# A change to a kernel

A Trainium2 kernel in raw Bass. Each change is traced through the code before it is run; then its result is given, and at the end why.

## The inputs

From the reference program:

~~~python
D_MODEL = 1024
BATCH = 1
SEQ = 1024
DEPTH = 1
MIX_WIDTH = D_MODEL
HEAD_DIM = 64
ATT_WIDTH = MIX_WIDTH // 2
ATT_HEADS = ATT_WIDTH // HEAD_DIM
IDX_HEADS = 4
IDX_DIM = HEAD_DIM
TOPK_MAX = 256
Q_BLOCK = 128
ROPE_THETA = 10000.0
INDEXER_SCALE = (IDX_HEADS ** -0.5) * (IDX_DIM ** -0.5)
SSD_WIDTH = MIX_WIDTH - ATT_WIDTH
SSD_HEAD_DIM = 64
SSD_HEADS = SSD_WIDTH // SSD_HEAD_DIM
SSD_GROUPS = 2
D_STATE = 64
CONV_WIDTH = 4
CONV_CH = SSD_WIDTH + 2 * SSD_GROUPS * D_STATE
CHUNK = 128
N_GROUPS_MOE = 4
EXPERTS_PER_GROUP = 4
N_EXPERTS = N_GROUPS_MOE * EXPERTS_PER_GROUP
TOP_K_IN_GROUP = 2
EXPERT_FF = 256
ALPHA = (2 * DEPTH) ** 0.25
BETA = (8 * DEPTH) ** -0.25
LN_EPS = 1e-5
IN_SPLIT_SIZES = (ATT_WIDTH, HEAD_DIM, HEAD_DIM, IDX_HEADS * IDX_DIM, IDX_DIM, IDX_HEADS, SSD_WIDTH, CONV_CH, SSD_HEADS)
IN_WIDTH = sum(IN_SPLIT_SIZES)
IN_SPLIT_POINTS = tuple(int(v) for v in np.cumsum(IN_SPLIT_SIZES)[:-1])
DEPTH_2 = 2
GRID_W = 64
NA_WIN_H = 8
NA_WIN_W = 16
def setup_inputs(seed=0):
    out = dict(first_inputs(seed))
    for name, value in second_inputs(seed + 1).items():
        if name != "x":
            out[name + "_2"] = value
    return out
def setup_inputs(seed=0):
    import zlib
    import numpy as np
    out = dict(_drawn_inputs(seed))
    spreads = {}
    factors = {'b_route_group': 5.802, 'b_route_expert': 5.144, 'swa_sink_2': 8.0, 'mla_q_norm_2': 2.681}
    for name, (base, spread) in spreads.items():
        noise = np.random.default_rng([zlib.crc32(name.encode()), seed]).standard_normal(out[name].shape)
        drawn = base * np.exp(spread * noise) if base else spread * noise
        out[name] = jnp.asarray(drawn.astype(out[name].dtype))
    for name, factor in factors.items():
        out[name] = (out[name] * factor).astype(out[name].dtype)
    return out
~~~

## The kernel

This version passes the check below. Parts that the changes do not touch are left out, as marked.

~~~python
from contextlib import ExitStack
import numpy as np
import concourse.bass as bass
from concourse import mybir
F32 = mybir.dt.float32
F32R = mybir.dt.float32r
U32 = mybir.dt.uint32
U16 = mybir.dt.uint16
I16 = mybir.dt.int16
BF16 = mybir.dt.bfloat16
ALU = mybir.AluOpType
ACT = mybir.ActivationFunctionType
AX = mybir.AxisListType
P = 128
S = 1024
D = 1024
T = S // P
KD = D // P
HALF = 512
BANK = 512
HEADS = 8
HD = 64
# ... lines 23 to 25 left out
SSD_HEADS = 8
# ... lines 27 to 39 left out
GRID_W = 64
GRID_H = S // GRID_W
NA_HEADS = 4
NA_H = 8
NA_W = 16
# ... lines 45 to 51 left out
QUERY_CHUNKS = (0, 1, 4, 5, 6)
# ... lines 53 to 60 left out
        self.before = None
# ... lines 62 to 73 left out
        self.book = book
        self.drain = drain
        self.names = names + (("moved",) if meanwhile else ())
        self.meanwhile = meanwhile
    def __enter__(self):
        book = self.book
# ... lines 80 to 84 left out
        block = self.opened.enter_context(nc.Block(no_gpsimd_drain=not self.drain))
        old = runs_of(book.before.sems) if book.before else []
        @block.sync
        def _(sp):
            for some in old:
                sp.sem_clear(some)
            for to, what in self.meanwhile:
                sp.dma_start(to, what).then_inc(self.sems[-1], 16)
        self.block = block
# ... lines 94 to 99 left out
            def _(sp):
                sp.wait_ge(self.sems[-1], 16 * len(self.meanwhile))
# ... lines 102 to 104 left out
        self.book.before = self
# ... lines 106 to 109 left out
    def step(self, ins):
        ins.then_inc(self.sem, 1)
        self.n += 1
        self.eng.wait_ge(self.sem, self.n)
def tile(t, size=P):
    return slice(t * size, (t + 1) * size)
def spread(ap, shape):
    return ap.unsqueeze(len(shape) - 1).broadcast_to(shape)
def turn(book, ps, ident, rows, turned, width, gain=None, meanwhile=()):
# ... lines 119 to 123 left out
        def _(pe):
            for g, (c, h) in enumerate(groups):
                if g >= 8:
                    if g % 2:
                        pe.wait_ge(by_dve, g // 2 - 3)
                    else:
                        pe.wait_ge(by_act, g // 2 - 3)
                for j in range(4):
                    t = 4 * h + j
                    last = nc.tensor.transpose(ps[:, g % 8, tile(j)], rows[:, t, tile(c)], ident[:, :])
                last.then_inc(full, 1)
        @block.scalar
        def _(act):
            for g, (c, h) in enumerate(groups):
                if g % 2 == 0:
                    act.wait_ge(full, g + 1)
                    out = turned[:, c, tile(h, HALF)]
                    if gain is None:
                        nc.scalar.activation(out, ps[:, g % 8, :], ACT.Copy).then_inc(by_act, 1)
                    else:
                        nc.scalar.activation(out, ps[:, g % 8, :], ACT.Copy, scale=gain[:, c:c + 1]).then_inc(by_act, 1)
        @block.vector
        def _(dve):
            for g, (c, h) in enumerate(groups):
                if g % 2 == 1:
                    dve.wait_ge(full, g + 1)
                    out = turned[:, c, tile(h, HALF)]
                    if gain is None:
                        nc.vector.tensor_copy(out, ps[:, g % 8, :]).then_inc(by_dve, 1)
                    else:
                        nc.vector.tensor_scalar(out, ps[:, g % 8, :], gain[:, c:c + 1], None,
                                                ALU.mult).then_inc(by_dve, 1)
def turn_split(book, ps, ident, rows, high, low, width, gain=None):
    nc = book.nc
    groups = [(c, h) for c in range(width // P) for h in range(2)]
    with Stage(book, "turned_full", "high_ready", "low_ready") as (block, full, high_ready, low_ready):
        @block.tensor
        def _(pe):
            for g, (c, h) in enumerate(groups):
                if g >= 8:
                    pe.wait_ge(low_ready, g - 7)
                for j in range(4):
                    last = nc.tensor.transpose(ps[:, g % 8, tile(j)], rows[:, 4 * h + j, tile(c)], ident[:, :])
                last.then_inc(full, 1)
        @block.scalar
        def _(act):
            for g, (c, h) in enumerate(groups):
                act.wait_ge(full, g + 1)
                out = high[:, c, tile(h, HALF)]
                if gain is None:
                    nc.scalar.activation(out, ps[:, g % 8, :], ACT.Copy).then_inc(high_ready, 1)
                else:
                    nc.scalar.activation(out, ps[:, g % 8, :], ACT.Copy, scale=gain[:, c:c + 1]).then_inc(high_ready, 1)
        @block.vector
        def _(dve):
            for g, (c, h) in enumerate(groups):
                dve.wait_ge(high_ready, g + 1)
                out = low[:, c, tile(h, HALF)]
                top = high[:, c, tile(h, HALF)].bitcast(F32)
                if gain is None:
                    nc.vector.tensor_tensor(out, ps[:, g % 8, :], top, ALU.subtract).then_inc(low_ready, 1)
                else:
                    nc.vector.scalar_tensor_tensor(out=out, in0=ps[:, g % 8, :], scalar=gain[:, c:c + 1], in1=top,
                                                   op0=ALU.mult, op1=ALU.subtract).then_inc(low_ready, 1)
def split_products(nc, out, pairs, halfway=None):
    terms = [t for lh, ll, rh, rl in pairs for t in ((lh, rh), (lh, rl), (ll, rh))]
# ... lines 190 to 192 left out
        last = nc.tensor.matmul(out, left, right, start=(n == 0), stop=(n == len(terms) - 1))
    return last
def keep_busy(nc, out, ident, turns):
    for _ in range(turns):
# ... lines 197 to 203 stand in the diff
    halves = [(pair["keys"] + BANK - 1) // BANK for pair in pairs]
    half_first = [sum(halves[:p]) for p in range(N)]
    chunks = [pair["keys"] // P for pair in pairs]
# ... lines 207 to 209 left out
    start = [widest - pair["keys"] for pair in pairs]
    sinks = [pair["sink"] for pair in pairs[:PLACES]]
# ... lines 212 to 218 left out
    with ExitStack() as ctx, Stage(
# ... lines 220 to 223 left out
        sb = lambda name, shape: ctx.enter_context(nc.sbuf_tensor(f"{name}{book.count}", shape, F32))
# ... lines 225 to 238 left out
            def _(sp):
                for to, what in transfers:
                    sp.dma_start(to, what).then_inc(loaded, 16)
# ... lines 242 to 298 left out
        def _(act):
            def exponential(p, i):
# ... lines 301 to 310 left out
                nc.scalar.activation(probs[:, p % 2, i, cols], logits[:, p % PLACES, i, cols], ACT.Exp, scale=scale,
                                     bias=less[:, p % 4, i:i + 1],
# ... lines 313 to 340 left out
        def _(dve):
# ... lines 342 to 375 left out
            def write(p):
# ... lines 377 to 382 left out
                nc.vector.tensor_tensor(pair["out"].rearrange("p (h d) -> p h d", d=HD),
                                        ps[:, 7, tile(p % 2)].rearrange("p (h d) -> p h d", d=HD),
                                        spread(over[:, p % 2, :], [P, 2, HD]), ALU.mult).then_inc(written, 1)
            if any(s is not None for s in sinks):
                for n, sink in enumerate(sinks):
                    nc.vector.tensor_scalar(logits[:, n, :, widest:widest + 1].rearrange("p i o -> p (i o)"), sink,
                                            1.0 / scale, None, ALU.mult)
# ... lines 390 to 393 left out
            maxima(1)
            for p in range(N):
# ... lines 396 to 401 stand in the diff
            write(N - 2)
            write(N - 1)
def attend_latent(book, ps, ident, q, k, v, mix, scale, meanwhile):
    nc = book.nc
    H, PAIRS = MLA_HEADS, MLA_HEADS // 2
    N = T * H
    with ExitStack() as ctx, Stage(
# ... lines 409 to 412 left out
        sb = lambda name, shape: ctx.enter_context(nc.sbuf_tensor(f"{name}{book.count}", shape, F32))
# ... lines 414 to 536 left out
                                   "turned_full", "first_cos", "cos_done", "sin_done", "rotated") as (block, *sems):
# ... lines 538 to 540 left out
        sb = lambda name, shape: ctx.enter_context(nc.sbuf_tensor(name, shape, F32))
# ... lines 542 to 546 left out
        def _(sp):
            for k in range(KD):
                sp.dma_start(wt[:, k, :, :], A["w_turned_index"][:, k]).then_inc(slab_in[k], 16)
                sp.dma_start(xt[:, k, :], A["xt"][tile(k), :]).then_inc(slab_in[k], 16)
            sp.dma_start(wr[:, :, :], A["w_rows_small"]).then_inc(w_rows_in, 16)
            for to, what in ((turner[:, :], A["turner64"]), (cos, halves(A["cos64"])), (sin, halves(A["sin64"]))):
                sp.dma_start(to, what).then_inc(tables_in, 16)
# ... lines 554 to 582 left out
        def _(pool):
            pool.wait_ge(tables_in, 48)
            for m in range(1, M):
                pool.wait_ge(kept, 2 * m + 2)
                nc.gpsimd.tensor_tensor(halves(by_cos[:, m, :]), halves(raw[:, INDEX_CHUNKS[m], :]), cos,
                                        ALU.mult).then_inc(cos_done, 1)
        @block.scalar
        def _(act):
            for m in range(M):
                for h in range(2):
                    act.wait_ge(full, 2 * m + h + 1)
                    nc.scalar.activation(raw[:, INDEX_CHUNKS[m], tile(h, HALF)], ps[:, 2 * m + h, :],
                                         ACT.Copy).then_inc(kept, 1)
            for t in range(T):
                act.wait_ge(small_full, t + 1)
                nc.scalar.activation(small[:, t, :], ps[:, 6 + t % 2, 0:SMALL], ACT.Copy).then_inc(small_read, 1)
# ... lines 599 to 617 left out
def choose_keys(book, ps, A, xt, raw, small, xbc, z, masks, moff, spare, turner, cos, sin, meanwhile):
# ... lines 619 to 637 left out
    with ExitStack() as ctx, Stage(book, "causal_in", "w_in0", "w_in1", "w_in2", "w_z_in", "edge_zero", "projected",
# ... lines 639 to 645 left out
        sb = lambda name, shape: ctx.enter_context(nc.sbuf_tensor(name, shape, F32))
# ... lines 647 to 684 left out
        def _(pool):
            nc.gpsimd.memset(xbc[:, :, 0:CONV - 1], 0.0).then_inc(edge_zero, 1)
            for n in range(ROTATED):
                pool.wait_ge(kept, kept_of[n])
                if n >= 1:
                    pool.wait_ge(rotated, n)
                nc.gpsimd.tensor_tensor(halves(by_cos), halves(raw[:, OTHER_CHUNKS[n], :]), cos,
                                        ALU.mult).then_inc(cos_done, 1)
# ... lines 693 to 741 left out
        def _(act):
# ... lines 743 to 748 left out
            def count(keys, edges, into):
                for n in range(NA):
                    width = score[ND + n].shape[1]
                    ins = nc.scalar.activation(over[:, n * S:n * S + width], keys[n], ACT.Sign,
                                               bias=edges[:, n:n + 1], accum_out=into[:, n:n + 1])
                chain.step(ins)
            def search(keys, edges, wanted, bits):
                for b in range(bits - 1, -1, -1):
                    count(keys, edges, signs)
                    for n in range(NA):
                        ins = nc.scalar.activation(taken[:, n:n + 1], signs[:, n:n + 1], ACT.Sign,
                                                   bias=wanted[:, n:n + 1])
                    chain.step(ins)
                    for n in range(NA):
                        ins = nc.scalar.activation(edges[:, n:n + 1], taken[:, n:n + 1], ACT.Identity,
                                                   bias=edges[:, n:n + 1], scale=-(2.0 ** (b - 1)))
# ... lines 765 to 786 left out
            for n in range(NA):
                ins = nc.scalar.activation(wanted_low[:, n:n + 1], signs[:, n:n + 1], ACT.Identity,
                                           bias=wanted_low[:, n:n + 1])
# ... lines 790 to 802 left out
        def _(dve):
# ... lines 804 to 902 left out
            for n, sc in enumerate(score):
# ... lines 904 to 922 left out
                                                          op0=ALU.is_le, op1=ALU.mult))
                chain.step(nc.vector.tensor_tensor(above, above, equal, ALU.add))
# ... lines 925 to 937 stand in the diff
        u3 = sb("u3", [P, T, H])
        adt = sb("adt", [P, T, H])
        cum = sb("cum", [P, T, H])
        less_cum = sb("less_cum", [P, T, H])
        grown = sb("grown", [P, T, H])
# ... lines 943 to 952 stand in the diff
                for g in range(T * 2):
                    t, part = divmod(g, 2)
                    if g >= 6:
                        pe.wait_ge(read, g - 5)
# ... lines 957 to 960 left out
                pe.wait_ge(adt_ready, 1)
                nc.tensor.matmul(ps[:, 6, 0:T * H], upto[:, :], adt[:, :, :].rearrange("p t h -> p (t h)"),
# ... lines 963 to 968 stand in the diff
                act.wait_ge(exp_x, 1)
                nc.scalar.activation(u1[:, :, :], u1[:, :, :], ACT.Exp, scale=-1.0).then_inc(exp_a, 1)
                act.wait_ge(one_more, 1)
                nc.scalar.activation(u3[:, :, :], u2[:, :, :], ACT.Ln).then_inc(logged, 1)
                for g in range(T * 2):
                    t, part = divmod(g, 2)
                    act.wait_ge(full, g + 1)
                    w = HALF if part == 0 else P
                    nc.scalar.activation(xs[:, t, part * HALF:part * HALF + w], ps[:, g % 6, 0:w],
                                         ACT.Copy).then_inc(read, 1)
                act.wait_ge(cum_read, 1)
                nc.scalar.activation(grown[:, :, :], cum[:, :, :], ACT.Exp).then_inc(fades, 1)
                nc.scalar.activation(fade[:, :, :], u1[:, :, :], ACT.Exp).then_inc(fades, 1)
                nc.scalar.activation(last_fade[:, :, :], u2[:, :, :], ACT.Exp).then_inc(fades, 1)
            @block.vector
            def _(dve):
                chain = Chain(dve, steps)
                over = bias[:, :].unsqueeze(1).broadcast_to([P, T, H])
                chain.step(nc.vector.tensor_tensor(dt[:, :, :], raw_dt, over, ALU.add))
                chain.step(nc.vector.tensor_scalar(u1[:, :, :], dt[:, :, :], -1.0, None, ALU.mult))
                nc.vector.tensor_tensor(u1[:, :, :], u1[:, :, :], dt[:, :, :], ALU.max).then_inc(exp_x, 1)
                dve.wait_ge(exp_a, 2)
                nc.vector.tensor_scalar(u2[:, :, :], u1[:, :, :], 1.0, None, ALU.add).then_inc(one_more, 1)
                dve.wait_ge(one_more, 1)
                dve.wait_ge(logged, 1)
# ... lines 994 to 1002 left out
                rate = a_log[:, :].unsqueeze(1).broadcast_to([P, T, H])
                chain.step(nc.vector.tensor_tensor(adt[:, :, :], dt[:, :, :], rate, ALU.mult))
                nc.vector.tensor_scalar(adt[:, :, :], adt[:, :, :], -1.0, None, ALU.mult).then_inc(adt_ready, 1)
                dve.wait_ge(cum_full, 2)
                cums = ps[:, 6, 0:T * H].rearrange("p (t h) -> p t h", t=T)
                lasts = ps[:, 7, 0:T * H].rearrange("p (t h) -> p t h", t=T)
                chain.step(nc.vector.tensor_copy(cum[:, :, :], cums))
# ... lines 1010 to 1023 stand in the diff
            xdec = sb("xdec", [P, 2, H * HD])
            state = sb("state", [P, G * HD])
            state_new = sb("state_new", [P, G * HD])
            fade_pair = sb("fade_pair", [P, T, G])
            skipped = sb("skipped", [P, 2, H * HD])
            yo = sb("yo", [P, H * HD])
            junk = sb("junk2_ssd", [P, 2, HALF])
# ... lines 1031 to 1044 stand in the diff
                    if c >= 1:
                        pe.wait_ge(pairs_ready, 2 * c)
                    for g in range(2):
                        half = slice(g * STATE, (g + 1) * STATE)
# ... lines 1049 to 1056 stand in the diff
                        inside(c + 1)
                    pe.wait_ge(x_ready, c + 1)
                    if c >= 1:
# ... lines 1060 to 1072 left out
                    pe.wait_ge(pairs_ready, 2 * c + 2)
                    for h in range(H):
                        last = nc.tensor.matmul(ps[:, 4, h * HD:(h + 1) * HD], pairs[:, c % 2, h, :],
                                                xdt[:, c % 2, h * HD:(h + 1) * HD], start=True, stop=True,
                                                skip_group_check=True)
                    last.then_inc(inner_full, 1)
# ... lines 1079 to 1082 left out
            def _(act):
                def square(c):
                    act.wait_ge(gated, c + 1)
# ... lines 1086 to 1089 left out
                for c in range(T):
                    act.wait_ge(spans_full, c + 1)
                    if c >= 1:
                        act.wait_ge(pairs_ready, 2 * c)
                    for h in range(H):
                        ins = nc.scalar.activation(spans[:, h, :], ps[:, h // 4, tile(h % 4)], ACT.Exp,
                                                   bias=less_cum[:, c, h:h + 1])
                    ins.then_inc(spans_ready, 1)
# ... lines 1098 to 1101 left out
                act.wait_ge(means, 1)
                nc.scalar.activation(root[:, :], ss[:, :], ACT.Sqrt).then_inc(roots, 1)
            @block.gpsimd
# ... lines 1105 to 1110 stand in the diff
                        .then_inc(decayed, 1)
                pool.wait_ge(decayed, 2)
                for c in range(T):
                    if c >= 2:
                        pool.wait_ge(inner_full, c - 1)
                        pool.wait_ge(y_ready, c - 1)
                    nc.gpsimd.tensor_tensor(heads(xdt[:, c % 2, :]), heads(xs[:, c, 0:HALF]),
                                            spread(dt[:, c, :], [P, H, HD]), ALU.mult).then_inc(pool_steps, 1)
                    pool.wait_ge(pool_steps, c + 1)
                    nc.gpsimd.tensor_tensor(heads(xdec[:, c % 2, :]), heads(xdt[:, c % 2, :]),
                                            spread(fade[:, c, :], [P, H, HD]), ALU.mult).then_inc(x_ready, 1)
                    nc.gpsimd.tensor_tensor(heads(skipped[:, c % 2, :]), heads(xs[:, c, 0:HALF]),
                                            spread(skip[:, :], [P, H, HD]), ALU.mult).then_inc(skip_ready, 1)
            @block.vector
            def _(dve):
# ... lines 1126 to 1136 stand in the diff
                    if c >= 2:
                        dve.wait_ge(inner_full, c - 1)
                    for g in range(2):
# ... lines 1140 to 1151 stand in the diff
                    if c == 0:
                        dve.wait_ge(decayed, 2)
                        nc.vector.tensor_copy(state[:, :], ps[:, 6, 0:256]).then_inc(state_ready, 1)
                    else:
                        dve.wait_ge(outer_full, c)
                        chain.step(nc.vector.tensor_tensor(heads(state_new[:, :]), heads(state[:, :]),
                                                           spread(fade_pair[:, c, :], [P, G, HD]), ALU.mult))
# ... lines 1159 to 1161 left out
                    dve.wait_ge(inner_full, c + 1)
# ... lines 1163 to 1174 left out
                    dve.wait_ge(y_ready, c + 1)
                    nc.vector.tensor_tensor(y, y, z[:, c, :], ALU.mult).then_inc(gated, 1)
                dve.wait_ge(gated, T)
# ... lines 1178 to 1187 stand in the diff
    with ExitStack() as ctx, Stage(book, "w_in2", "w_in3", "rows_in0", "rows_in1", "rows_in2",
                                   "rows_in3", "rows_in4", "rows_in5", "rows_in6", "rows_in7",
                                   "group_squares", "group_means", "group_roots", "grouped", "split_full",
                                   "split_high", "split_low", "route_in", "high_ready",
                                   "low_ready", "gained", "full", "read", "squares", "means", "roots", "dve_steps",
                                   "normed", "turned_full", "turned_read", "routed", "kept0", "kept1", "kept2", "kept3",
# ... lines 1194 to 1202 left out
        w_high = ctx.enter_context(nc.sbuf_tensor(f"w_high{book.count}", [P, KD, D], F32R))
        w_low = ctx.enter_context(nc.sbuf_tensor(f"w_low{book.count}", [P, KD, D], F32R))
# ... lines 1205 to 1207 left out
        ss, root = stats[:, 0, 0:T], stats[:, 1, 0:T]
# ... lines 1209 to 1414 left out
def mix_out_norm(book, ps, A, ident, high, low, rows, gain, shift, stats, logit):
    nc = book.nc
    W = logit.shape[2]
    units = [(h, slice(4 * q, 4 * q + 4)) for h in range(2) for q in range(2)]
    with ExitStack() as ctx, Stage(book, "w_in0", "w_in1", "w_in2", "w_in3", "rows_in0", "rows_in1", "rows_in2",
# ... lines 1420 to 1429 left out
        w_high = ctx.enter_context(nc.sbuf_tensor(f"w_high{book.count}", [P, KD, D], F32R))
        w_low = ctx.enter_context(nc.sbuf_tensor(f"w_low{book.count}", [P, KD, D], F32R))
        turned = ctx.enter_context(nc.sbuf_tensor("turned_tiles", [P, 2, KD, P], F32))
        w_route = ctx.enter_context(nc.sbuf_tensor("w_route", [P, KD, W], F32))
        bias = ctx.enter_context(nc.sbuf_tensor("b_route", [P, W], F32))
        bn = ctx.enter_context(nc.sbuf_tensor(f"bn{book.count}", [P, T, 2, 6], F32))
        mv = ctx.enter_context(nc.sbuf_tensor(f"mv{book.count}", [P, T, 2], F32))
        var, root = stats[:, 0, 0:T], stats[:, 1, 0:T]
# ... lines 1438 to 1605 left out
def route_one(book, A, logit, picked, weights, raw, meanwhile):
    nc = book.nc
    GR, PER = 4, 4
    with ExitStack() as ctx, Stage(book, "shifted", "exps", "dve_steps", "falling_ready", meanwhile=meanwhile) as (
            block, shifted, exps, steps, falling_ready):
        sb = lambda name, shape: ctx.enter_context(nc.sbuf_tensor(name, shape, F32))
# ... lines 1612 to 1620 left out
        both = sb("both", [P, T, PER])
        inner = sb("inner", [P, T, PER])
# ... lines 1623 to 1625 left out
        def _(sp):
            for e in range(RAW_SLOTS):
                sp.dma_start(raw[:, e, :], A["expert_units_1"][e]).then_inc(A["raw_in"][e], 16)
        @block.scalar
        def _(act):
            act.wait_ge(shifted, 1)
            nc.scalar.activation(b[:, :, :], b[:, :, :], ACT.Exp).then_inc(exps, 1)
            act.wait_ge(shifted, 2)
            nc.scalar.activation(second_w, second_w, ACT.Exp).then_inc(exps, 1)
        @block.gpsimd
        def _(pool):
            for j in range(4):
                nc.gpsimd.memset(falling[:, :, j], float(4 - j)).then_inc(falling_ready, 1)
# ... lines 1639 to 1678 left out
def place_tokens(book, ps, A, picked, ones, consts, slots, block_tokens, block_expert, block_slot, expert_ends):
    nc = book.nc
    E = EXPERTS
# ... lines 1682 to 1686 left out
        sb = lambda name, shape: ctx.enter_context(nc.sbuf_tensor(name, shape, F32))
        both = sb("both_picked", [P, E, T])
        inside = sb("inside_row", [P, E, T])
# ... lines 1690 to 1725 left out
        def _(pool):
            nc.gpsimd.memset(inside[:, :, 1:T], 1.0).then_inc(rows_ready, 1)
            nc.gpsimd.memset(inside[:, :, 0:1], 0.0).then_inc(rows_ready, 1)
# ... lines 1729 to 1791 left out
        sb = lambda name, shape, dt=F32: ctx.enter_context(nc.sbuf_tensor(name, shape, dt))
# ... lines 1793 to 1859 left out
                def step(b, half):
                    if there(b + 3):
                        gather(b + 3, 1 - half)
# ... lines 1863 to 1912 left out
                def step(b, half):
                    if there(b + 1):
                        up(b + 1, 1 - half, (0, 1))
                    turn_hid(b)
                    if there(b + 1):
                        up(b + 1, 1 - half, (2, 3))
                    if there(b + 2):
                        turn_rows(b + 2, half)
                    down(b, half)
# ... lines 1922 to 2057 left out
        var, root = stats[:, 0, 0:T], stats[:, 1, 0:T]
# ... lines 2059 to 2064 left out
        def _(sp):
            sp.dma_start(gain[:, :], gain_from).then_inc(gain_in, 16)
            sp.dma_start(shift[:, :], shift_from).then_inc(shift_in, 16)
            for t in range(T):
                if t in BY_DVE:
                    sp.wait_ge(shifted_dve, BY_DVE.index(t) + 1)
                else:
                    sp.wait_ge(shifted, by_pool.index(t) + 1)
                sp.dma_start(after[:, t, :], rows[:, t, :]).then_inc(stored, 16)
            sp.wait_ge(stored, 16 * T)
# ... lines 2075 to 2150 left out
def project_two(book, ps, A, layer, ident, high, low, qk, places, rows_out, scratch, band, sink, stats, summed, meanwhile):
# ... lines 2152 to 2168 left out
    raw = scratch[:, 4:8, :].rearrange("p (j a) b -> p j (a b)", j=2)
    PLACES = 6
    junk = scratch[:, 2:4, :]
    ss, root = stats[:, 0, 0:T], stats[:, 1, 0:T]
    mine = bass.ds(layer * P, P)
    with ExitStack() as ctx, Stage(book, "rows_in0", "rows_in1", "rows_in2", "rows_in3", "rows_in4", "rows_in5",
# ... lines 2175 to 2287 left out
        def _(act):
# ... lines 2289 to 2311 left out
            def keep(g):
# ... lines 2313 to 2315 left out
                if kind == "rows":
                    W = WIDTHS[m]
# ... lines 2318 to 2416 left out
    H = MLA_HEADS
# ... lines 2418 to 2432 left out
    root = stats[:, 1, 0:2 * T].rearrange("p (t n) -> p t n", n=2)
# ... lines 2434 to 2439 left out
        sb = lambda name, shape: ctx.enter_context(nc.sbuf_tensor(f"{name}{book.count}", shape, F32))
# ... lines 2441 to 2454 left out
        def _(sp):
            sp.dma_start(gain[:, :], A["latent_gain"][mine]).then_inc(gain_in, 16)
            sp.dma_start(wq[:, :, :], A["mla_w_uq"][mine]).then_inc(w_in, 16)
            sp.dma_start(wkv[:, :], A["mla_w_ukv"][mine]).then_inc(w_in, 16)
            sp.dma_start(turner[:, :], A["turner96"]).then_inc(tables_in, 16)
            sp.dma_start(cos[:, :], A["cos96"]).then_inc(tables_in, 16)
            sp.dma_start(sin[:, :], A["sin96"]).then_inc(tables_in, 16)
# ... lines 2462 to 2571 left out
        def _(pool):
            pool.wait_ge(tables_in, 48)
            for n, what in enumerate(turning):
                pool.wait_ge(read, place[what] + 1)
                if n >= 2:
                    pool.wait_ge(rotated, n - 1)
                nc.gpsimd.tensor_tensor(by_cos[0:MLA_D, n % 2, :], turned(n), cos[0:MLA_D, tile(what[1], HALF)],
                                        ALU.mult).then_inc(cos_done, 1)
# ... lines 2580 to 2637 left out
        sb = lambda name, shape, dt=F32: ctx.enter_context(nc.sbuf_tensor(f"{name}{book.count}", shape, dt))
# ... lines 2639 to 2649 left out
        def _(sp):
            for what, to in units:
                sp.dma_start(to, what).then_inc(units_in, 16)
            sp.wait_ge(units_in, 16 * len(units))
        @block.tensor
        def _(pe):
            pe.wait_ge(aff_ready, 1)
            for j in range(T // 2):
                last = nc.tensor.transpose(ps[0:BOTH, 0, tile(j)], by_half[:, j, :, :].rearrange("p h e -> p (h e)"),
                                           ident[:, :])
            last.then_inc(aff_turned, 1)
            pe.wait_ge(chosen, 1)
            for n in range(4):
                last = nc.tensor.transpose(ps[:, 2, n * BOTH:(n + 1) * BOTH], lists[:, n, :], ident[0:BOTH, 0:BOTH])
            last.then_inc(slots_full, 1)
        @block.scalar
        def _(act):
            act.wait_ge(shifted, 1)
            nc.scalar.activation(aff[:, :, :], aff[:, :, :], ACT.Exp).then_inc(exps, 1)
# ... lines 2669 to 2702 left out
UNITS, UP_UNITS, RAW_UNITS = 12, 8, 6
# ... lines 2704 to 2707 left out
def experts_two(book, ps, A, layer, taken_in, summed, kept, ident, gain, gates, index, raw, rows_dram, sum_dram):
    nc = book.nc
    UP, RING, AHEAD = UP_UNITS, 6, 4
    with ExitStack() as ctx:
        sb = lambda name, shape, dt=F32: ctx.enter_context(nc.sbuf_tensor(f"{name}{book.count}", shape, dt))
# ... lines 2713 to 2726 left out
        with Stage(book, *unit_sems, "high_ready", "low_ready", "unit_used", "x_turned", "x_high_ready",
# ... lines 2728 to 2733 left out
            def _(sp):
                def load_unit(e, n):
                    sp.wait_ge(low_ready, e * UNITS + n - RAW_UNITS + 1)
                    sp.dma_start(raw[n % RAW_UNITS], expert_unit(A, layer, e, n)).then_inc(unit_in[n % RAW_UNITS], 16)
                for n in range(RAW_UNITS, UNITS):
                    load_unit(0, n)
                with sp.Fori(1, EXPERTS) as e:
                    for n in range(UNITS):
                        load_unit(e, n)
# ... lines 2743 to 2826 left out
            def _(act):
# ... lines 2828 to 2833 left out
                def high_x(e):
                    for h in range(2):
                        act.wait_ge(x_turned, 2 * e + h + 1)
                        for j in range(4):
                            c = 4 * h + j
                            ins = nc.scalar.activation(x_high[:, c, :], ps[:, h, tile(j)], ACT.Copy,
                                                       scale=gain[:, c:c + 1])
# ... lines 2841 to 2871 left out
            def _(dve):
# ... lines 2873 to 2886 left out
                def hidden(e, h):
# ... lines 2888 to 2891 left out
                def low_hid(e, h):
                    dve.wait_ge(h_high_ready, 2 * e + h + 1)
                    four = slice(4 * h, 4 * h + 4)
# ... lines 2895 to 2934 left out
def neighbourhood_pairs(qk, v, bias, bias_mid, out):
    pairs = []
# ... lines 2937 to 2949 left out
def sparse_pairs(raw, small, masks, moff, out):
    pairs = []
    for t in range(T):
        keys = (t + 1) * P
        mask = masks[:, moff[t]:moff[t] + keys]
        values = [small[:, c, V0:V0 + HD] for c in range(t + 1)]
        for j in range(HEADS // 2):
            pairs.append(dict(q=raw[:, j, tile(t)], k=(raw[0:HD, 6, 0:keys], raw[HD:P, 6, 0:keys]), keys=keys,
                              add=(mask, mask), values=(values, values), out=out[:, t, tile(j)], sink=None))
    return pairs
def window_pairs(qk, v, band, sink, out):
    pairs = []
# ... lines 2962 to 2972 left out
def block_one(book, ps, A, ident, ones, stats):
    nc = book.nc
    moff = [P * t * (t + 1) // 2 for t in range(T)]
    sb = lambda ctx, name, shape: ctx.enter_context(nc.sbuf_tensor(name, shape, F32))
    with ExitStack() as mid:
        heads_out = sb(mid, "heads_out", [P, T, D])
        ssd = heads_out[:, :, HALF:D]
        with ExitStack() as choice:
# ... lines 2981 to 2986 stand in the diff
                turner = sb(early, "turner", [P, P])
                cos, sin = ssd[:, 0:2, :], ssd[:, 2:4, :]
                upto = sb(early, "upto", [P, P])
# ... lines 2990 to 2996 stand in the diff
                    choose_keys(book, ps, A, xt, raw, small, xbc, z, masks, moff, ssd[:, 4:8, :], turner, cos, sin,
# ... lines 2998 to 3007 stand in the diff
            gain = sb(part, "ln1_gain", [P, D])
            shift = sb(part, "ln1_shift", [P, D])
            high = part.enter_context(nc.sbuf_tensor("mix_high", [P, KD, S], F32R))
            low = part.enter_context(nc.sbuf_tensor("mix_low", [P, KD, S], F32R))
            mix_out_norm(book, ps, A, ident, high, low, rows, (gain, A["ln1_g"].broadcast_to([P, D])),
                         (shift, A["ln1_b"].broadcast_to([P, D])), stats, logit[:, :, :])
        weights = sb(mid, "pick_weights", [P, 2, T])
        slots = mid.enter_context(nc.sbuf_tensor("slots", [P, 2, T], U32))
        with ExitStack() as part:
# ... lines 3017 to 3021 left out
            with ExitStack() as choice:
                picked = sb(choice, "picked", [P, 2, T, EXPERTS])
                consts = [sb(choice, "onwards", [P, P]), sb(choice, "count", [P, P]), sb(choice, "eights", [P, 8]),
# ... lines 3025 to 3038 left out
        def _(sp):
            for to, what in pairs:
                sp.dma_start(to, what).then_inc(loaded, 16)
            sp.wait_ge(loaded, 16 * len(pairs))
def block_two(book, ps, A, ident, stats):
    nc = book.nc
    sb = lambda ctx, name, shape, dt=F32: ctx.enter_context(nc.sbuf_tensor(f"{name}{book.count}", shape, dt))
# ... lines 3046 to 3053 left out
def layer_two(book, ps, A, layer, taken_in, summed, kept, ident, stats, sb):
    nc = book.nc
    with ExitStack() as whole:
# ... lines 3057 to 3066 left out
        with ExitStack() as attention:
# ... lines 3068 to 3073 left out
            with ExitStack() as near:
# ... lines 3075 to 3081 left out
                bias = sb(near, "na_bias", [P, NA_HEADS, (2 * NA_H - 2) * GRID_W])
# ... lines 3083 to 3107 left out
        with ExitStack() as part:
            more = sb(part, "more_raw", [P, RAW_UNITS - 4, 2048])
            as_units = mix[:, :, :].rearrange("p (n a) d -> p n (a d)", a=2)
            raw = [as_units[:, n, :] for n in range(4)] + [more[:, n, :] for n in range(RAW_UNITS - 4)]
# ... lines 3112 to 3115 left out
def finish_two(book, A, summed, stats, sb):
    nc = book.nc
    ss, root = stats[:, 0, 0:T], stats[:, 1, 0:T]
    with ExitStack() as ctx:
        rows = sb(ctx, "final_rows", [P, T, D])
# ... lines 3121 to 3124 left out
        with Stage(book, *row_sems, "gain_in", "squares", "means", "roots", "inverses", "scaled", "stored") as (
# ... lines 3126 to 3129 left out
            def _(sp):
                sp.dma_start(gain[:, :], A["final_norm"].broadcast_to([P, D])).then_inc(gain_in, 16)
                sp.wait_ge(summed, 16 * EXPERTS * LAYERS)
                for t in range(T):
                    sp.dma_start(rows[:, t, :], A["residual_rows"][:, t, :]).then_inc(row_in[t], 16)
                for t in range(T):
                    sp.wait_ge(scaled, t + 1)
                    sp.dma_start(A["out"][tile(t), :], out[:, t, :]).then_inc(stored, 16)
                sp.wait_ge(stored, 16 * T)
# ... lines 3139 to 3153 left out
            def _(dve):
                def scale(t):
# ... lines 3156 to 3170 left out
def program(nc, A):
    with ExitStack() as ctx:
        ps = ctx.enter_context(nc.psum_tensor("ps", [P, 8, BANK], F32))
        ident = ctx.enter_context(nc.sbuf_tensor("ident", [P, P], F32))
        ones = ctx.enter_context(nc.sbuf_tensor("ones", [P, P], F32))
        stats = ctx.enter_context(nc.sbuf_tensor("stats", [P, 2, 3 * T], F32))
        book = Book(nc)
# ... lines 3178 to 3186 left out
        load(book, [(ident[:, :], A["ident"]), (ones[:, :], A["ones"])])
        block_one(book, ps, A, ident, ones, stats)
        block_two(book, ps, A, ident, stats)
def constants():
    f = np.float32
    out = {"ident": np.eye(P, dtype=f), "ones": np.ones((P, P), f)}
# ... lines 3193 to 3199 stand in the diff
    out["causal"] = np.ascontiguousarray(hidden.T)
    def rope(dim, before, after):
        inv = (f(10000.0) ** (-np.arange(0, dim, 2, dtype=f) / f(dim))).astype(f)
        ang = np.arange(S, dtype=f)[:, None] * inv[None, :]
        c, s = np.cos(ang).astype(f).T, np.sin(ang).astype(f).T
        cos = np.concatenate([np.ones((before, S), f), c, c, np.ones((after, S), f)])
        sin = np.concatenate([np.zeros((before, S), f), s, s, np.zeros((after, S), f)])
# ... lines 3207 to 3217 left out
    inside = (c[None, :] >= first[:, None]) & (c[None, :] < first[:, None] + NA_W)
# ... lines 3219 to 3241 left out
    rows = lambda w: w.reshape(experts, KD, P, D).transpose(0, 2, 1, 3)
# ... lines 3243 to 3255 left out
    A = constants()
# ... lines 3257 to 3270 left out
        A[n] = i[n]
# ... lines 3272 to 3283 left out
    rows = np.concatenate([r(512, 768), r(768, 1024), r(1024, 1152), r(1696, 1824), r(1152, 1184)])
# ... lines 3285 to 3315 left out
    A = {n: nc.dram_tensor("in_" + n, a.shape, mybir.dt.from_np(a.dtype), kind="ExternalInput").ap()
         for n, a in arrays.items()}
# ... lines 3318 to 3321 left out
~~~

## The check

Each version is built for the chip and then run in the instruction-level simulator with its race detector on. The run must end, and the outputs must be finite and agree with the reference within bounds. A version can fail by a data race, a semaphore race, a deadlock, NaN or inf, wrong values, a read of memory that it has not written, or a refusal by the build. The simulator fills memory that was never written with NaN and refuses most reads of bytes that still belong to an earlier tile.

## Change 1, to the kernel above

~~~diff
--- before.py
+++ after.py
@@ -197,7 +197,7 @@
         nc.tensor.transpose(out, ident[:, :], ident[:, :])
 def halves(ap):
     return ap.rearrange("p (a b) -> p a b", a=2)
-def attend_pairs(book, ps, ident, pairs, scale, widest, tables=None):
+def attend_pairs(book, ps, ident, pairs, scale, widest, tables=None, gated=None):
     nc = book.nc
     N = len(pairs)
     PLACES, SUMS = 3, 5
@@ -396,6 +396,11 @@
                 if p + 2 < N:
                     maxima(p + 2)
                 copy_groups(p)
+                if gated and 4 <= p < 4 + T:
+                    rows, root, weight = gated
+                    nc.vector.scalar_tensor_tensor(out=rows[:, p - 4, :], in0=rows[:, p - 4, :],
+                                                   scalar=root[:, p - 4:p - 3], in1=weight, op0=ALU.mult,
+                                                   op1=ALU.mult)
                 if p >= 3:
                     write(p - 3)
             write(N - 3)
@@ -925,13 +930,13 @@
                 chain.step(nc.vector.tensor_scalar(sc, above, 0.0, HIDE, ALU.is_equal, ALU.mult))
 def state_space(book, ps, A, ident, ones, mixed, small, z, ssd, consts):
     nc = book.nc
-    upto, bias, a_log, skip, norm_w = consts
+    upto, bias, a_log, skip, hidden, places, root = consts
     H = SSD_HEADS
+    TH = T * H
     G = H // 2
     with ExitStack() as ctx:
         sb = lambda name, shape: ctx.enter_context(nc.sbuf_tensor(name, shape, F32))
         xs = sb("xs", [P, T, 5 * P])
-        hidden = sb("hidden", [P, 4, P])
         dt = sb("dt", [P, T, H])
         u1 = sb("u1", [P, T, H])
         u2 = sb("u2", [P, T, H])
@@ -943,10 +948,16 @@
         fade = sb("fade", [P, T, H])
         last_fade = sb("last_fade", [P, T, H])
         ss = sb("ss_ssd", [P, T])
-        root = sb("root_ssd", [P, T])
-        with Stage(book, "full", "read", "exp_a", "exp_x", "one_more", "logged", "adt_ready", "cum_full", "cum_read",
-                   "fades", "dve_steps", meanwhile=[(hidden[:, :, :], A["hidden"])]) as (
-                block, full, read, exp_a, exp_x, one_more, logged, adt_ready, cum_full, cum_read, fades, steps):
+        rounded = lambda name, shape: ctx.enter_context(nc.sbuf_tensor(name, shape, F32R))
+        ident_r = rounded("ident_r", [P, P])
+        hidden_r = rounded("hidden_r", [P, 4, P])
+        chunk_r = rounded("chunk_r", [TH, T, P])
+        cum_high = rounded("cum_high", [TH, P])
+        cum_low = sb("cum_low", [TH, P])
+        with Stage(book, "full", "read", "exp_a", "exp_x", "one_more", "logged", "adt_ready", "cum_full", "turned_full",
+                   "cum_read", "fades", "dve_steps") as (
+                block, full, read, exp_a, exp_x, one_more, logged, adt_ready, cum_full, turned_full, cum_read,
+                fades, steps):
             raw_dt = small[:, :, DT0:DT0 + H]
             @block.tensor
             def _(pe):
@@ -963,6 +974,14 @@
                                  start=True, stop=True).then_inc(cum_full, 1)
                 nc.tensor.matmul(ps[:, 7, 0:T * H], ones[:, :], adt[:, :, :].rearrange("p t h -> p (t h)"),
                                  start=True, stop=True).then_inc(cum_full, 1)
+                pe.wait_ge(read, 12)
+                nc.tensor.matmul(ps[0:TH, 5, 0:P], adt[:, :, :].rearrange("p t h -> p (t h)"), upto[:, :],
+                                 start=True, stop=True, skip_group_check=True).then_inc(turned_full, 1)
+            @block.gpsimd
+            def _(pool):
+                nc.gpsimd.tensor_copy(ident_r[:, :], ident[:, :])
+                nc.gpsimd.tensor_copy(hidden_r[:, :, :], hidden[:, :].unsqueeze(1).broadcast_to([P, 4, P]))
+                nc.gpsimd.tensor_copy(chunk_r[:, :, :], spread(places[0:TH, H:H + T], [TH, T, P]))
             @block.scalar
             def _(act):
                 nc.scalar.activation(a_log[:, :], a_log[:, :], ACT.Exp).then_inc(exp_a, 1)
@@ -1010,14 +1029,19 @@
                 chain.step(nc.vector.tensor_scalar(less_cum[:, :, :], cum[:, :, :], -1.0, None, ALU.mult))
                 chain.step(nc.vector.tensor_copy(u2[:, :, :], lasts))
                 nc.vector.tensor_tensor(u1[:, :, :], u2[:, :, :], cum[:, :, :], ALU.subtract).then_inc(cum_read, 1)
-        with Stage(book, "a_upto_ready", "spans_full", "spans_ready", "pairs_full", "pairs_ready", "x_ready",
+                dve.wait_ge(turned_full, 1)
+                chain.step(nc.vector.tensor_copy(cum_high[:, :], ps[0:TH, 5, 0:P]))
+                nc.vector.tensor_tensor(cum_low[:, :], ps[0:TH, 5, 0:P], cum_high[:, :].bitcast(F32),
+                                        ALU.subtract)
+        with Stage(book, "sums_ready", "spans_full", "spans_ready", "pairs_full", "pairs_ready", "x_ready",
                    "inner_full", "outer_full", "state_full", "state_ready", "decayed", "skip_ready", "y_ready",
                    "gated", "squares", "means", "roots", "pool_steps", "dve_steps") as (
-                block, a_upto_ready, spans_full, spans_ready, pairs_full, pairs_ready, x_ready, inner_full,
+                block, sums_ready, spans_full, spans_ready, pairs_full, pairs_ready, x_ready, inner_full,
                 outer_full, state_full, state_ready, decayed, skip_ready, y_ready, gated, squares, means, roots,
                 pool_steps, steps), ExitStack() as inner:
             sb = lambda name, shape: inner.enter_context(nc.sbuf_tensor(name, shape, F32))
-            a_upto = sb("a_upto", [P, H, P])
+            sums_high = inner.enter_context(nc.sbuf_tensor("sums_high", [TH, H, P], F32R))
+            sums_low = inner.enter_context(nc.sbuf_tensor("sums_low", [TH, H, P], F32R))
             spans = sb("spans", [P, H, P])
             pairs = sb("pairs", [P, 2, H, P])
             xdt = sb("xdt", [P, 2, H * HD])
@@ -1031,14 +1055,18 @@
             @block.tensor
             def _(pe):
                 def span(c):
-                    pe.wait_ge(a_upto_ready, c + 1)
+                    if c == 0:
+                        pe.wait_ge(sums_ready, 2)
+                    if c >= 1:
+                        pe.wait_ge(spans_ready, c)
                     for h in range(2):
-                        if c >= 1 and h == 0:
-                            pe.wait_ge(spans_ready, c)
-                        nc.tensor.matmul(ps[:, h, :], ident[:, :], hidden[:, :, :].rearrange("p a b -> p (a b)"),
+                        four = slice(4 * h, 4 * h + 4)
+                        nc.tensor.matmul(ps[:, h, :], ident_r[:, :], hidden_r[:, :, :].rearrange("p a b -> p (a b)"),
                                          start=True, stop=False)
-                        last = nc.tensor.matmul(ps[:, h, :], ones[:, :],
-                                                a_upto[:, 4 * h:4 * h + 4, :].rearrange("p a b -> p (a b)"),
+                        nc.tensor.matmul(ps[:, h, :], chunk_r[:, c, :],
+                                         sums_high[:, four, :].rearrange("p a b -> p (a b)"), start=False, stop=False)
+                        last = nc.tensor.matmul(ps[:, h, :], chunk_r[:, c, :],
+                                                sums_low[:, four, :].rearrange("p a b -> p (a b)"),
                                                 start=False, stop=True)
                     last.then_inc(spans_full, 1)
                 def inside(c):
@@ -1049,8 +1077,8 @@
                         last = nc.tensor.matmul(ps[:, 2 + g, 0:P], mixed[half, 4, tile(c)], mixed[half, 5, tile(c)],
                                                 start=True, stop=True)
                     last.then_inc(pairs_full, 1)
+                inside(0)
                 span(0)
-                inside(0)
                 span(1)
                 for c in range(T):
                     if c + 1 < T:
@@ -1105,6 +1133,8 @@
             def _(pool):
                 def heads(ap):
                     return ap.rearrange("p (h d) -> p h d", d=HD)
+                nc.gpsimd.tensor_tensor(sums_low[:, :, :], cum_low[:, :].unsqueeze(1).broadcast_to([TH, H, P]),
+                                        spread(places[0:TH, 0:H], [TH, H, P]), ALU.mult).then_inc(sums_ready, 1)
                 for g in range(2):
                     half = slice(g * STATE, (g + 1) * STATE)
                     nc.gpsimd.tensor_copy(fade_pair[half, :, :], last_fade[half, :, g * G:(g + 1) * G])\
@@ -1126,11 +1156,6 @@
                 def heads(ap):
                     return ap.rearrange("p (h d) -> p h d", d=HD)
                 chain = Chain(dve, steps)
-                def steps_upto(c):
-                    if c >= 1:
-                        dve.wait_ge(spans_full, c)
-                    nc.vector.tensor_tensor(a_upto[:, :, :], upto[:, :].unsqueeze(1).broadcast_to([P, H, P]),
-                                            spread(adt[:, c, :], [P, H, P]), ALU.mult).then_inc(a_upto_ready, 1)
                 def pairs_of(c):
                     dve.wait_ge(spans_ready, c + 1)
                     dve.wait_ge(pairs_full, c + 1)
@@ -1140,12 +1165,11 @@
                         nc.vector.tensor_tensor(pairs[:, c % 2, 4 * g:4 * g + 4, :], spans[:, 4 * g:4 * g + 4, :],
                                                 ps[:, 2 + g, 0:P].unsqueeze(1).broadcast_to([P, 4, P]),
                                                 ALU.mult).then_inc(pairs_ready, 1)
-                steps_upto(0)
-                steps_upto(1)
+                nc.vector.tensor_tensor(sums_high[:, :, :],
+                                        cum_high[:, :].bitcast(F32).unsqueeze(1).broadcast_to([TH, H, P]),
+                                        spread(places[0:TH, 0:H], [TH, H, P]), ALU.mult).then_inc(sums_ready, 1)
                 pairs_of(0)
                 for c in range(T):
-                    if c + 2 < T:
-                        steps_upto(c + 2)
                     if c + 1 < T:
                         pairs_of(c + 1)
                     dve.wait_ge(state_full, c + 1)
@@ -1178,10 +1202,7 @@
                 dve.wait_ge(squares, T)
                 nc.vector.tensor_scalar(ss[:, :], ss[:, :], 1.0 / HALF, LN_EPS, ALU.mult, ALU.add).then_inc(means, 1)
                 dve.wait_ge(roots, 1)
-                chain.step(nc.vector.reciprocal(root[:, :], root[:, :]))
-                for c in range(T):
-                    nc.vector.scalar_tensor_tensor(out=ssd[:, c, :], in0=ssd[:, c, :], scalar=root[:, c:c + 1],
-                                                   in1=norm_w[:, :], op0=ALU.mult, op1=ALU.mult)
+                nc.vector.reciprocal(root[:, :], root[:, :])
 def mix_out_square(book, ps, A, mine, ident, high, low, w, gain_row, gain, rows, stats, junk, logit):
     nc = book.nc
     units = [(h, slice(4 * q, 4 * q + 4)) for h in range(2) for q in range(2)]
@@ -2981,6 +3002,8 @@
             raw = sb(choice, "raw", [P, ROPE_CHUNKS, S])
             small = sb(choice, "small", [P, T, SMALL])
             masks = sb(choice, "masks", [P, moff[T - 1] + S])
+            norm_w = sb(choice, "norm_w", [P, BANK])
+            root = sb(choice, "root_ssd", [P, T])
             with ExitStack() as early:
                 xbc = sb(early, "xbc", [P, XBC_CHUNKS, S + CONV - 1])
                 z = heads_out[:, :, 0:HALF]
@@ -2990,7 +3013,8 @@
                 dt_bias = sb(early, "dt_bias", [P, SSD_HEADS])
                 a_log = sb(early, "a_log", [P, SSD_HEADS])
                 skip = sb(early, "skip", [P, SSD_HEADS])
-                norm_w = sb(early, "norm_w", [P, BANK])
+                hidden = sb(early, "hidden", [P, P])
+                places = sb(early, "places", [P, SSD_HEADS + T])
                 with ExitStack() as projection:
                     xt = sb(projection, "xt", [P, KD, S])
                     project_index(book, ps, A, ident, xt, raw, small, turner, cos, sin)
@@ -2998,10 +3022,12 @@
                                 [(upto[:, :], A["upto"]), (dt_bias[:, :], A["dt_bias"].broadcast_to([P, SSD_HEADS])),
                                  (a_log[:, :], A["a_log"].broadcast_to([P, SSD_HEADS])),
                                  (skip[:, :], A["d_skip"].broadcast_to([P, SSD_HEADS])),
+                                 (hidden[:, :], A["hidden"]), (places[:, :], A["places"]),
                                  (norm_w[:, :], A["ssd_norm_w"].broadcast_to([P, BANK]))])
                 state_space(book, ps, A, ident, ones, xbc[:, :, 0:S], small, z, ssd,
-                            (upto, dt_bias, a_log, skip, norm_w))
-            attend_pairs(book, ps, ident, sparse_pairs(raw, small, masks, moff, heads_out), HD ** -0.5, S)
+                            (upto, dt_bias, a_log, skip, hidden, places, root))
+            attend_pairs(book, ps, ident, sparse_pairs(raw, small, masks, moff, heads_out), HD ** -0.5, S,
+                         gated=(ssd, root, norm_w[:, :]))
         rows = heads_out
         logit = sb(mid, "logit", [P, T, 4 + EXPERTS])
         with ExitStack() as part:
@@ -3193,7 +3219,10 @@
     out["upto"] = np.triu(np.ones((P, P), f))
     out["onwards"] = np.tril(np.ones((P, P), f))
     hidden = np.where(np.arange(P)[:, None] <= np.arange(P)[None, :], f(0), f(HIDE)).astype(f)
-    out["hidden"] = np.ascontiguousarray(np.broadcast_to(hidden[:, None, :], (P, 4, P)))
+    out["hidden"] = hidden
+    row = np.arange(P)[:, None]
+    out["places"] = np.concatenate([row % SSD_HEADS == np.arange(SSD_HEADS), row // SSD_HEADS == np.arange(T)],
+                                   axis=1).astype(f)
     out["count"] = np.ascontiguousarray(np.broadcast_to(np.arange(P, dtype=f), (P, P)))
     out["eights"] = np.ascontiguousarray(np.broadcast_to(np.arange(8, dtype=f) * P, (P, 8)))
     out["token"] = np.arange(S, dtype=f).reshape(T, P).T
~~~

### Trace

1. Hunks in order.
 - `attend_pairs` gains `gated`; its DVE loop scales `rows[:, p - 4, :]` for p = 4..11.
 - `state_space` takes `hidden, places, root` and sets TH = 64.
 - Its first stage drops the `meanwhile` load and adds `turned_full`, F32R tiles `ident_r`, `hidden_r`, `chunk_r`, `cum_high`, and F32 `cum_low`.
 - PE adds one matmul into bank 5, and Pool adds three copies.
 - DVE adds the copy and subtraction out of bank 5.
 - The second stage replaces `a_upto`/`a_upto_ready` with `sums_high`, `sums_low`/`sums_ready`.
 - `span` becomes three F32R matmuls per bank (banks 0 and 1), and `inside(0)` moves ahead of `span(0)`.
 - The final DVE gating loop is removed.
 - `norm_w` and `root` move to `choice`; `hidden`, `places` enter `early` with two loads; the constants change shape.

2. Is the algebra the same? Old: `ones` against `upto * adt[:, c, h]` gives sum over k ≤ q of adt[k,c,h] on every partition. New: lhsT `adt` viewed as [128, 64] and rhs `upto` give row t*8+h, column q, the same sum. `places[:, 0:8]` is row % 8 == h, so `sums_*[row, h, q]` keeps only matching heads. `chunk_r[row, c, :]` is row // 8 == c. For c=3, h=5 only row 29 survives both masks. For c=7, h=7 it is row 63, inside TH. `ident_r` with `hidden_r` adds `hidden[p, q]` four times over the heads, as the old [P,4,P] constant did. The values agree.

3. Precision. `cum_high` is the F32R rounding of the sum; `cum_low` is the fp32 remainder, rounded to F32R in `sums_low`. Masks are 0 or 1, so the products are exact. The residue is a rounding of a remainder, far below the sum's own rounding. `HIDE` is defined in left-out lines; its sign and use with Exp drive hidden entries to zero, and rounding it does not change that unless it sits at the edge of the range.

4. Bank 5 in the first stage. Transposes use bank g % 6 for g = 0..15, so bank 5 sees g = 5 and 11. ACT increments `read` once per g in order; `pe.wait_ge(read, 12)` needs g = 11 read. Groups 12..15 use banks 0..3. ACT may still read those while DVE reads bank 5, a different bank. DVE waits `turned_full` 1, so PE has finished in bank 5. `cum_full` is still 2. Could PE's wait loop back? ACT's 16 reads need only `full`, already issued by PE, and `logged`'s chain, which needs no bank 5. No cycle.

5. DVE tail. `cum_high` is written under `chain.step`, which waits on its own increment before the subtraction reads it through `bitcast(F32)`. One PSUM input and one SBUF input, both [64, 128], are legal. `cum_low` has no increment; its readers are in the next stage. The Stage's exit lines are partly left out; the flag printed at the Block opening exempts only GpSimd from a drain, so DVE is drained there.

6. That flag raises a question for Pool: `nc.Block(no_gpsimd_drain=not self.drain)`. The three Pool copies carry no increment, and no printed Stage passes a drain argument. If Pool is not drained, may PE read `ident_r`, `hidden_r` or `chunk_r` too early? PE's first read is in `span(0)`, behind `pe.wait_ge(sums_ready, 2)`. Only two increments exist: DVE's `sums_high` and Pool's `sums_low`. A value of 2 therefore needs both. Pool's `sums_low` is issued after the copies. The Trainium skill's GPSIMD reference says cores are not synchronised with each other, yet each core starts instruction N+1 only after its share of N, and an instruction completes when all eight are done. Completion of `sums_low` thus implies all shares of the three copies. `inside(0)`, moved ahead of the wait, reads only `mixed`. The race is closed by that wait.

7. Does Pool itself read anything Pool wrote? `sums_low` reads `cum_low` (DVE, previous stage) and `places` (DMA). The copies read `ident`, `hidden`, `places`. None is Pool-written. Pool touches no PSUM here.

8. Who fills `hidden` and `places`? Both are in the `meanwhile` list of `choose_keys`; its loads count on `taps_in`, and the wait for `16 * (2 + len(meanwhile))` adapts to the longer list. Shapes are [128,128] and [128,16], matching the constants. `out["causal"]` still uses the local `hidden`, unaffected.

9. Second-stage loops. PE: `inside(0)`, `span(0)` after sums, `span(1)` after `spans_ready` 1. ACT at c=0 waits `spans_full` 1 and increments `spans_ready` to 1. DVE `pairs_of(0)` needs `spans_ready` 1 and `pairs_full` 1, then raises `pairs_ready` to 2. PE `inside(1)` needs 2; ACT c=1 needs `spans_full` 2 and `pairs_ready` 2. Middle, c=4: `inside(5)` waits `pairs_ready` 10, supplied by `pairs_of(4)` in DVE's trip 3. `span(c)` for c=7 waits `spans_ready` 7, after chunk 6's Exp released banks 0 and 1. The call for later spans is in left-out lines; it was there before and the wait in `span` still protects the banks. No cycle appears.

10. Removed waits. `steps_upto(c)` waited `spans_full` c only to protect `a_upto` from PE. The sums tiles are written once. `pairs` slots still wait `inner_full` c-1; bank 2+g still waits `pairs_full`; `spans` overwrites wait `pairs_ready`. Nothing relied on the removed waits.

11. Stage end. `root` is written by ACT Sqrt; DVE waits `roots` 1, then takes the reciprocal. Its reader is DVE in the next stage, after the DVE drain.

12. Deferred gating. There are 8*4 = 32 pairs, so p = 4..11 all occur; rows 0..7 are each scaled once, and `root[:, p-4:p-3]` is the right column. `ssd` is heads_out columns 512..1023, while attention writes `out[:, t, tile(j)]`, j < 4, columns 0..511. Disjoint. ACT's squares of `ssd` ended in the stage before. `norm_w` and `root` live in `choice`, open until after this call. The scaled rows are next read after this stage. The added DVE operation carries no increment, so no count shifts, and its neighbours touch other bytes.

13. Operand rules and space. Both F32R operands meet in each matmul, with K = 128 or 64 and 512 columns, one bank. Pool writing an F32R tile by copy or multiply is not ruled on by the Trainium skill; these are typed F32R outputs, so the rounding is explicit. State-space growth is 7680 + 8192 + 576 − 2048 − 4096 = 10304 bytes. Printed shapes, taking 8 rope chunks, 6 conv chunks and a SMALL near 76, total about 188 KB against about 208 KiB. `choose_keys` grows by 608 bytes and sparse attention by 2080; their totals cannot be formed.

14. Weighing: no fault follows from the printed lines. The riskiest access is PE's read of the three Pool-written tiles across the stage end, closed in any case by `pe.wait_ge(sums_ready, 2)` with `sums_low` issued after the copies on Pool. Residual doubt lies in how the detector credits Pool order and in the builder's view of Pool F32R writes. The forecast is a pass.

Verdict before the run: it passes the check (chance of passing: 80 in 100).

### Result

The version passed the check. It also gave the right result on a Trainium2 chip.

## Why change 1 passed

A near version failed with a data race:

~~~text
PsumBankConflict: PSUM bank conflict (core 0): DVE READ(ps) and the earlier Activation READ(ps) both use PSUM bank 7, partitions 0-31, and nothing orders them: the earlier instruction is Activation instruction #288 and engine DVE is only synchronized with Activation instructions through #281.
Prior Instruction I-1878 : ACT Activation wait:S[turned_full_4]>=1 out=[dt.float32r@cum_high_set:[[128, 64], [1, 128]]] in=[dt.float32@ps_set+3840:[[4096, 64], [1, 128]], 0, 1, 0] func=ActivationFunctionType.Copy  update:S[high_read_4]++1
[cut]
~~~

From that version to this one (the hunks that bear on the fault; 3 others are left out):

~~~diff
--- before.py
+++ after.py
@@ -1032,6 +1031,6 @@
                 nc.vector.tensor_tensor(u1[:, :, :], u2[:, :, :], cum[:, :, :], ALU.subtract).then_inc(cum_read, 1)
                 dve.wait_ge(turned_full, 1)
-                dve.wait_ge(high_read, 1)
-                nc.vector.tensor_tensor(cum_low[:, :], ps[0:TH, 7, 2 * P:3 * P], cum_high[:, :].bitcast(F32),
+                chain.step(nc.vector.tensor_copy(cum_high[:, :], ps[0:TH, 5, 0:P]))
+                nc.vector.tensor_tensor(cum_low[:, :], ps[0:TH, 5, 0:P], cum_high[:, :].bitcast(F32),
                                         ALU.subtract)
         with Stage(book, "sums_ready", "spans_full", "spans_ready", "pairs_full", "pairs_ready", "x_ready",
~~~

The place that could most easily have broken is the PSUM bank that holds the turned sums. In the near version the product went to bank 7 (`ps_set+3840` is 7 * 512 + 256), and ACT read it there after `turned_full`. DVE also reads bank 7 through `lasts`, after `cum_full` 2 only. The `high_read` wait comes after that read, so nothing orders the two.

The message does not name the DVE instruction, but the `lasts` copy is likely. At `cum_full` 2 DVE knows ACT through PE's last `read` wait, g - 5 = 10. Six more reads follow, then the copy: 281 + 7 = 288, if the ids count ACT's activations one by one.

The passing version takes ACT out of the hand-over. DVE makes both `cum_high` and `cum_low`, with `chain.step` between them. The product moves to bank 5, whose last ACT read is g = 11, the twelfth. `pe.wait_ge(read, 12)` orders that read before the matmul, and `dve.wait_ge(turned_full, 1)` carries the order to DVE. Later ACT copies use banks 0 to 3.

The rule comes from the message and the Trainium skill's PSUM page: two engines on one bank and quadrant need an order, reads against reads included, even at disjoint columns.

The trace in hindsight. The forecast was right. Step 4 decided it: it counted the bank 5 uses, g = 5 and 11, matched `read` 12 to g = 11 and saw no ACT access left in that bank. 

Step 14 ranked the Pool-written tiles as the riskiest access; the near run broke at the bank that held its turned sums, bank 7; step 4 checks the bank that holds them here, bank 5. Steps 5 and 11 rested on the left-out Stage exit. Step 3 rested on the left-out `HIDE`, and step 13's total of about 188 KB on guessed widths. The pass settles for this version the doubts about Pool writing F32R tiles, the detector's view of Pool order, and space. The chip run gave the right result, though one right result does not prove every order.

To carry over. When a product is put into spare columns of a PSUM bank, list every engine that touches that bank and quadrant, reads included, and find the wait that orders each pair. A wait placed after the engine's own earlier read does not order that read after the other engine's.
